# A change to a kernel

A Trainium2 kernel in raw Bass. Each change is traced through the code before it is run; then its result is given, and at the end why.

## The inputs

From the reference program:

~~~python
D_MODEL = 1024
BATCH = 1
SEQ = 512
DEPTH = 2
POOL_GROUPS = 4
POOL_WINDOWS = (2, 4, 8, 16)
POOL_WIDTH = 3 * D_MODEL // 8
POOL_GROUP_DIM = POOL_WIDTH // POOL_GROUPS
CONV_WIDTH = 3 * D_MODEL // 8
HEAD_DIM = 64
DIL_CONFIGS = ((128, 1), (512, 4), (2048, 16))
HEADS_PER_GROUP = 4
ATTN_HEADS = HEADS_PER_GROUP * len(DIL_CONFIGS)
ATTN_WIDTH = ATTN_HEADS * HEAD_DIM
ATTN_OUT_WIDTH = HEADS_PER_GROUP * HEAD_DIM
ROT_DIM = HEAD_DIM // 4
ROPE_THETA = 500000.0
QUERY_BLOCK = 128
N_BRANCHES = 3
IN_SPLITS = (POOL_WIDTH, CONV_WIDTH, CONV_WIDTH, CONV_WIDTH, ATTN_WIDTH, ATTN_WIDTH, ATTN_WIDTH, N_BRANCHES * D_MODEL)
IN_WIDTH = POOL_WIDTH + 3 * CONV_WIDTH + 3 * ATTN_WIDTH + N_BRANCHES * D_MODEL
MEM_LEN = 256
MEM_HEADS = 4
MEM_HEAD_DIM = D_MODEL // 8
MEM_WIDTH = MEM_HEADS * MEM_HEAD_DIM
D_FF = ((8 * D_MODEL // 3 + 127) // 128) * 128
CONV_K = 3
RMS_EPS = 1e-6
GRID_W = 64
CTX_LEN = 256
ROPE_THETA_2 = 10000.0
NORM_EPS = 1e-6
NEG_INF = -1e30
C_V = 64
def setup_inputs(seed=0):
    out = dict(first_inputs(seed))
    for name, value in second_inputs(seed + 1).items():
        if name != "x":
            out[name + "_2"] = value
    return out
def setup_inputs(seed=0):
    import zlib
    import numpy as np
    out = dict(_drawn_inputs(seed))
    spreads = {}
    factors = {'ada_b_2': 5.683,
     'norm_g_2': 3.206,
     'ab_sink_2': 64.0,
     'diff_lambda_2': 8.0,
     'diff_subln_g_2': 8.0,
     'mla_q_norm_g_2': 8.0,
     'mla_kv_norm_g_2': 7.593}
    for name, (base, spread) in spreads.items():
        noise = np.random.default_rng([zlib.crc32(name.encode()), seed]).standard_normal(out[name].shape)
        drawn = base * np.exp(spread * noise) if base else spread * noise
        out[name] = jnp.asarray(drawn.astype(out[name].dtype))
    for name, factor in factors.items():
        out[name] = (out[name] * factor).astype(out[name].dtype)
    return out
~~~

## The kernel

This version passes the check below. Parts that the changes do not touch are left out, as marked.

~~~python
from contextlib import ExitStack
import numpy as np
import concourse.bass as bass
from concourse import mybir
ALU = mybir.AluOpType
ACT = mybir.ActivationFunctionType
F32 = mybir.dt.float32
F32R = mybir.dt.float32r
BF16 = mybir.dt.bfloat16
I32 = mybir.dt.int32
AX_X = mybir.AxisListType.X
P = 128
# ... lines 13 to 22 left out
PG = 96
CW = 384
CT = CW // P
HD = 64
# ... lines 27 to 53 left out
class Counts:
# ... lines 55 to 60 left out
    def next(self, sem, k=1, view=""):
        key = (sem.name, view)
        self.here[key] = self.here.get(key, 0) + k
        return self.outer.get(key, 0) + self.here[key]
    def turn(self, what):
        return self.count(what) % 4
    def at(self, sem, k, view=""):
        return self.here.get((sem.name, view), 0) + k
    def count(self, what):
        n = self.here.get(what, 0)
# ... lines 71 to 75 left out
def two_blocks(nc, A, out):
    with ExitStack() as ctx:
# ... lines 78 to 107 left out
        sq = keep("sq", [P, 2, TC])
# ... lines 109 to 211 left out
        pt = ctx.enter_context(nc.psum_tensor("pt", [P, 2, 512], F32))
        ob = [ctx.enter_context(nc.psum_tensor(f"ob{i}", [P, 512], F32)) for i in range(2)]
        GATE = [sq[:, 0, 0:SEQ], sq[:, 1, 0:SEQ], ysum[:, 0:SEQ]]
# ... lines 215 to 225 left out
        def sem(name):
            return ctx.enter_context(nc.semaphore(name))
# ... lines 228 to 238 left out
        pt_free = sem("pt_free")
        act_step, dve_step = sem("act_step"), sem("dve_step")
# ... lines 241 to 277 left out
        ob_free = [sem(f"ob_free{i}") for i in range(2)]
# ... lines 279 to 285 left out
        s_tr, s_copied, s_pv = sem("s_tr"), sem("s_copied"), sem("s_pv")
# ... lines 287 to 290 left out
        def past(e, s):
            e.sem_inc(s, 1)
# ... lines 293 to 298 left out
        def bank(s, T, M=P):
# ... lines 300 to 305 left out
        def release(e, s, T):
            for i in (s,) if T <= 512 else (s % 2, s % 2 + 2):
                e.sem_inc(acc_free[i], 1)
# ... lines 309 to 334 left out
        def rows_of(W, l, k0, n, col, width=P, rows=P):
            w = W[bass.ds(l, 1), k0:k0 + n * rows, bass.ds(col, width)]
            return w.rearrange("o (k p) m -> p (o k) m", p=rows)
        def head(e, c):
            n = c.count("head")
            if n < len(slabs):
                s, (tiles, w, dmas) = n % RING, slabs[n]
                e.wait_ge(landed[s], c.next(landed[s], 16 * dmas))
                for rows, a, b in tiles:
                    e.activation(whi[0:rows, s, a:b, 0:w], wraw[0:rows, s, a:b, 0:w], ACT.Copy).then_inc(hi_ready, 1)
# ... lines 345 to 361 left out
        def slab(e, c, T, xh, xl, kts, M=P, fresh=0, free=True, c0=0, w0=0, ready=h_ready):
# ... lines 363 to 366 left out
            for j, (k, xk, rows) in enumerate(kts):
                if fresh:
                    e.wait_ge(ready, c.next(ready, fresh, view="slab"))
                for i in range(b):
                    cols = slice(c0 + i * n, c0 + i * n + n)
                    mm = mm3(e, bank(s, T, M)[:, i, :], whi[0:rows, w, k, w0:w0 + M], wlo[0:rows, w, k, w0:w0 + M],
                             xh[0:rows, xk, cols], xl[0:rows, xk, cols], j == 0, j == len(kts) - 1)
            mm.then_inc(slab_done, 1)
# ... lines 375 to 379 left out
        def give(e, sems):
            for s in sems:
                e.sem_inc(s, 1)
        def pe_stats(e, c, T):
            b, n = nb(T)
            e.wait_ge(pt_free, c.next(pt_free))
            for k in range(KT):
                e.wait_ge(sq_ready, c.next(sq_ready))
                for i in range(b):
                    mm = e.matmul(pt[:, i, 0:n], ones[:, :], sq[:, k % 2, i * n:i * n + n],
                                  start=k == 0, stop=k == KT - 1)
                mm.then_inc(sq_used, 1)
        def act_rstd(e, c, T, scale=1.0, to=None):
# ... lines 393 to 395 left out
            e.sem_inc(pt_free, 1)
            e.activation(r, r, ACT.Exp, scale=-0.5).then_inc(rstd_ready, 1)
        def pe_wave(e, c, T, xh, xl, M=P, fresh=1, free=True, stats=False):
# ... lines 399 to 403 left out
            if stats:
                e.wait_ge(pt_free, c.next(pt_free))
            b, n = nb(T)
            for w, s in at:
                for k in range(KT):
                    if s == at[0][1]:
                        if stats:
                            e.wait_ge(sq_ready, c.next(sq_ready))
                            e.matmul(pt[:, 0, 0:T], ones[:, :], sq[:, k % 2, 0:T], start=k == 0, stop=k == KT - 1)\
                             .then_inc(sq_used, 1)
                        e.wait_ge(h_ready, c.next(h_ready, fresh, view="slab"))
                    for i in range(b):
                        cols = slice(i * n, i * n + n)
                        mm = mm3(e, bank(s, T, M)[:, i, :], whi[:, w, k, 0:M], wlo[:, w, k, 0:M], xh[:, k, cols],
                                 xl[:, k, cols], k == 0, k == KT - 1)
                mm.then_inc(slab_done, 1)
        def act_boundary(e, c, g):
            for k in range(KT):
                e.wait_ge(x_ready, c.next(x_ready))
                e.activation(hh[:, k, 0:SEQ], xres[:, k, 0:SEQ], ACT.Copy, scale=g(k)).then_inc(h_hi, 1)
                e.wait_ge(sq_used, c.next(sq_used))
                e.activation(sq[:, k % 2, 0:SEQ], xres[:, k, 0:SEQ], ACT.Square).then_inc(sq_ready, 1)
# ... lines 426 to 444 left out
        def dve_scaled(e, c, to, s, M=P):
# ... lines 446 to 448 left out
            e.sem_inc(acc_free[s], 1)
        def act_prenorm(e, c, T, segs):
            for k in range(KT):
                e.wait_ge(x_ready, c.next(x_ready))
                e.wait_ge(sq_used, c.next(sq_used))
                e.activation(sq[:, k % 2, 0:T], xres[:, k, 0:T], ACT.Square).then_inc(sq_ready, 1)
# ... lines 455 to 457 left out
        def act_apply(e, c, hi, tiles, segs):
            for k in tiles:
                for a, b, _, B in segs:
                    e.wait_ge(t_ready, c.next(t_ready))
                    if B is None:
                        e.activation(hi[:, k, a:b], t2[:, k % 2, a:b], ACT.Copy).then_inc(h_hi, 1)
# ... lines 464 to 490 left out
        def pe_linear_y(e, c, T, xh, xl, kt, ready, ada=(), flush=False):
            kts = [(k, k, P) for k in range(kt)]
            def body(e, i):
                for j in range(2):
                    slab(e, c, T, xh, xl, kts, fresh=1 if ready and i + j == 0 else 0, ready=ready)
# ... lines 496 to 500 left out
        def act_linear_y(e, c, ada=(), flush=False, T=None, y=None):
            if y is not None:
                e.preload_act_table_set("natural_log_exp_and_others")
            for m in range(KT):
                head(e, c)
                passed(c)
                if y is not None:
# ... lines 508 to 510 left out
                    e.activation(ysum[:, 0:T] if m == 0 else sq[:, m % 2, 0:T], y[:, m, 0:T], ACT.Square)\
# ... lines 512 to 516 left out
        def dve_linear_y(e, c, T, y, first=True, last=True, ada=(), flush=False):
            def body(e, i):
                for j in range(2):
# ... lines 520 to 530 left out
                    if last and 2 <= m <= 6:
                        e.wait_ge(ysq_ready, c.next(ysq_ready, 2 if m == 2 else 1))
                        e.tensor_tensor(ysum[:, 0:T], ysum[:, 0:T], sq[:, (m - 1) % 2, 0:T], ALU.add).then_inc(ysq_used, 1)
# ... lines 534 to 541 left out
        def pe_postnorm(e, c, T):
            b, n = nb(T)
            e.wait_ge(pt_free, c.next(pt_free))
            e.wait_ge(ysum_ready, c.next(ysum_ready))
            for i in range(b):
                mm = e.matmul(pt[:, i, 0:n], ones[:, :], ysum[:, i * n:i * n + n], start=True, stop=True)
            mm.then_inc(ystat_done, 1)
        def pe_ynorm(e, c, T):
            b, n = nb(T)
            e.wait_ge(pt_free, c.next(pt_free))
            e.wait_ge(ysq_used, c.next(ysq_used, 5))
            for part, done in ((ysum, 0), (sq[:, 0, :], 7), (sq[:, 1, :], 1)):
                if done:
                    e.wait_ge(ysq_ready, c.next(ysq_ready, done))
                for i in range(b):
                    mm = e.matmul(pt[:, i, 0:n], ones[:, :], part[:, i * n:i * n + n], start=done == 0, stop=done == 1)
            mm.then_inc(ystat_done, 1)
# ... lines 559 to 580 left out
        ptf = pt[:, :, :].rearrange("p b n -> p (b n)")
        MX, NB, DEN, RD, ES, CF = 0, 4, 8, 12, 16, 24
        NB1, DEN1, RD1 = 34, 36, 38
        def scores_of(t, m):
            return acc[t["s"][m]][:, :, :].rearrange("p b n -> p (b n)")
        def instances(its):
            first, n = [], 0
            for t in its:
                first.append(n)
                n += len(t["maps"])
            return first, n
        def ends(tick):
            return tick and tick[3]
        def share(kt, n):
            return [(kt * i // n, kt * (i + 1) // n) for i in range(n)]
        def over(j, kt, n):
            return [(j, a, b, b == kt) for a, b in share(kt, n)]
        MAKES = ("rope", "plain", "v", "kv", "pool", "conv2", "feat")
        def jbank(s):
            return ob[1][:, :] if s is None else one(s)
        def jrelease(e, s):
            e.sem_inc(proj_free if s is None else acc_free[s], 1)
        def pe_flow(e, c, its, jobs, ticks, xh, xl, wide=False, extra=None):
            c0 = c.here.get("made", 0)
            first, total = instances(its)
            N, raws, fulls, combs = len(its), 0, 0, 0
            used, slot = [None, None], {}
            if its:
                take(e, c, acc_free + [pt_free])
            def ready(k):
                if c0 + k > c.at(s_ready, 0):
                    e.wait_ge(s_ready, c.next(s_ready, c0 + k - c.at(s_ready, 0)))
            def scores(n):
                side = [(n, m) for m in range(len(its[n]["maps"]))]
                if its[n].get("pair"):
                    if n % 2:
                        return
                    side = [(n, 0), (n + 1, 0)]
                for k, m in side:
                    b = its[k]["s"][m]
# ... lines 621 to 623 left out
                    used[b] = (its[k]["mask"] is not None, first[k] + m)
                pieces = len(its[n]["maps"][0])
                for p in range(pieces):
                    for x in range(3):
                        for k, m in side:
                            q_hi, q_lo, k_hi, k_lo, at = its[k]["maps"][m][p]
                            mm = e.matmul(scores_of(its[k], m)[:, at:at + k_hi.shape[-1]], q_lo if x == 2 else q_hi,
                                          k_lo if x == 1 else k_hi, start=x == 0, stop=x == 2)
                            if p == pieces - 1 and x == 2:
                                mm.then_inc(s_scores, 1)
            def values(j):
# ... lines 635 to 637 left out
                for i, cols in enumerate(j["tok"]):
                    tr = e.transpose(jbank(slot["s"])[:, i * j["n"]:i * j["n"] + j["n"]], j["raw"][j["r0"]:j["r0"] + j["n"], cols],
                                     ident[j["r0"]:j["r0"] + j["n"], j["r0"]:j["r0"] + j["n"]])
                tr.then_inc(s_vt, 1)
            def part(tick):
                j, k0, k1, last = tick
                t = jobs[j]
                if k0 == 0:
                    if t.get("fetch", True) and t["kind"] != "feat":
                        slot["work"] = weights(e, c)
                    slot["was"] = slot.get("s")
                    if wide:
                        slot["s"] = c.turn("slab")
                        claim(e, c, slot["s"], SEQ)
                    else:
                        slot["s"] = None
                        e.wait_ge(proj_free, c.next(proj_free))
                    if t.get("stats"):
                        e.wait_ge(pt_free, c.next(pt_free))
                s = slot["s"]
                if t["kind"] == "feat":
                    e.wait_ge(ob_free[0], c.at(ob_free[0], 1 + t["after"] - slot.get("pv", 0)))
                    for r in range(4):
                        mm = e.transpose(jbank(s)[:, r * P:r * P + P], t["src"][:, r, :], ident[:, :])
                    mm.then_inc(s_job, 1)
                    return
                w = slot["work"]
                cols = slice(t.get("c0", 0), t.get("c0", 0) + t["T"])
                for i, (k, xk, rows) in list(enumerate(t["kts"]))[k0:k1]:
                    if t.get("stats"):
                        e.wait_ge(sq_ready, c.next(sq_ready))
                        e.matmul(pt[:, 0, 0:SEQ], ones[:, :], sq[:, k % 2, 0:SEQ], start=k == 0, stop=k == KT - 1)\
                         .then_inc(sq_used, 1)
                    if t.get("fresh"):
                        e.wait_ge(h_ready, c.next(h_ready, t["fresh"], view="slab"))
                    mm = mm3(e, jbank(s)[0:t["M"], 0:t["T"]], whi[0:rows, w, k, 0:t["M"]], wlo[0:rows, w, k, 0:t["M"]],
                             xh[0:rows, xk, cols], xl[0:rows, xk, cols], i == 0, i == len(t["kts"]) - 1)
                if last:
                    mm.then_inc(slab_done if t.get("done", True) else s_job, 1)
            before = None
            for n in range(-1, max(N + 1, len(ticks))):
                tick = ticks[n + 1] if n + 1 < len(ticks) else None
                over_ = jobs[before[0]] if ends(before) else dict(kind="")
                vt = over_ if over_["kind"] in ("v", "kv") else None
                raws += vt is not None
                fulls += over_["kind"] in ("kv", "feat") or over_["kind"] == "plain" and not over_.get("rx")
                if n + 1 < N:
                    ready(its[n + 1]["need"])
# ... lines 686 to 691 stand in the diff
                        combs += 1
                        e.wait_ge(s_comb, c.at(s_comb, combs))
                        src = ysum
                    else:
                        e.wait_ge(s_probs, c.at(s_probs, first[n] + 1))
                        src = t2[:, n % 2, :]
                    if n:
                        e.wait_ge(s_copied, c.at(s_copied, n))
                    for j in range(len(t["v"])):
                        tr = e.transpose(ptf[:, j * P:j * P + P], src[:, j * P:j * P + P], ident[:, :])
# ... lines 702 to 717 stand in the diff
                    s, slot["s"] = slot["s"], slot["was"]
                    values(vt)
                    slot["s"] = s
                before = tick
                if extra and extra[0] == n:
                    extra[1]()
            c.keep("made", c0 + sum(j["kind"] in MAKES for j in jobs))
            for sem_, k in ((s_nb, total), (s_probs, total), (s_comb, combs), (s_copied, N), (s_raw, raws), (s_full, fulls)):
                c.next(sem_, k)
        def act_flow(e, c, its, jobs, ticks, wide=False, extra=None):
            first, total = instances(its)
            N, sums, raws, combs, dones, feats = len(its), 0, 0, 0, 0, 0
            def exps(n):
                t = its[n]
                w = len(t["v"]) * P
                if n and len(t["maps"]) == 2 and len(its[n - 1]["maps"]) == 1:
                    e.wait_ge(s_tr, c.at(s_tr, n))
                if n and len(its[n - 1]["maps"]) == 2:
                    e.wait_ge(s_comb, c.at(s_comb, combs))
                for m in range(len(t["maps"])):
                    e.wait_ge(s_nb, c.at(s_nb, first[n] + m + 1))
                    nb_, den = (NB + n % 4, DEN + n % 4) if m == 0 else (NB1 + n % 2, DEN1 + n % 2)
                    bias = small[:, nb_:nb_ + 1]
                    if t["sink"] is not None:
                        e.activation(small[:, ES + n % 4:ES + n % 4 + 1], sink[:, t["sink"]:t["sink"] + 1], ACT.Exp,
                                     bias=bias).then_inc(sink_ready, 1)
                    to = t2[:, n % 2 if len(t["maps"]) == 1 else m, 0:w]
                    src = to if t["mask"] is not None else scores_of(t, m)[:, t["c0"]:t["c0"] + w]
                    e.activation(to, src, ACT.Exp, bias=bias, scale=-1.0 if t["mask"] is not None else t["scale"],
                                 accum_out=small[:, den:den + 1]).then_inc(s_probs, 1)
# ... lines 748 to 762 stand in the diff
                if ends(before):
                    j = jobs[before[0]]
                    if j["kind"] in ("rope", "pool", "conv2") or j["kind"] == "plain" and j.get("rx"):
# ... lines 766 to 771 stand in the diff
                    if j["kind"] == "feat" or not j.get("done", True):
                        dones += 1
                        done = (s_job, c.at(s_job, dones))
                    else:
                        head(e, c)
                        done = (slab_done, c.next(slab_done))
                    A_ = jbank(s)
                    if j["kind"] in ("v", "kv"):
                        raws += 1
                        if not j.get("rx"):
                            if raws > 1:
                                e.wait_ge(s_vt, c.at(s_vt, raws - 1))
                            e.wait_ge(*done)
                            e.activation(j["raw"][0:j["M"], 0:j["T"]], A_[0:j["M"], 0:j["T"]], ACT.Copy).then_inc(s_raw, 1)
                        if j["kind"] == "kv":
                            e.activation(j["hi"], A_[0:j["span"], 0:j["T"]], ACT.Copy).then_inc(s_full, 1)
                    elif j["kind"] == "feat" or j["kind"] == "plain" and not j.get("rx"):
                        e.wait_ge(*done)
                        e.activation(j["hi"], A_[0:j["span"], 0:j["T"]], ACT.Copy).then_inc(s_full, 1)
# ... lines 791 to 793 left out
            for sem_, k in ((s_nb, total), (s_tr, N), (s_pv, N), (s_sum, sums), (s_vt, raws), (s_comb, combs), (s_job, dones)):
                c.next(sem_, k)
        def dve_flow(e, c, its, jobs, ticks, wide=False, extra=None):
            first, total = instances(its)
            N, his, fulls, vts, combs, dones, slots = len(its), 0, 0, 0, 0, 0, {}
            def col(k):
                return small[:, k:k + 1]
            def st(ins):
                ins.then_inc(dve_step, 1)
                e.wait_ge(dve_step, c.next(dve_step))
            def maxima(n, m):
                t = its[n]
                w, S = len(t["v"]) * P, scores_of(t, m)[:, t["c0"]:t["c0"] + len(t["v"]) * P]
                nb_ = col(NB + n % 4 if m == 0 else NB1 + n % 2)
                e.wait_ge(s_scores, c.at(s_scores, first[n] + m + 1))
                if t["mask"] is not None:
                    if n >= 2:
                        e.wait_ge(s_tr, c.at(s_tr, n - 1))
                    past(e, dve_past)
                    e.tensor_tensor_reduce(t2[:, n % 2, 0:w], S, t["mask"], -t["scale"], 3e38, ALU.add, ALU.min,
                                           nb_ if t["sink"] is None else col(MX + n % 2 * 2))\
                     .then_inc(s_nb if t["sink"] is None else dve_step, 1)
                    if t["sink"] is not None:
                        e.wait_ge(dve_step, c.next(dve_step))
                        e.tensor_tensor(nb_, col(MX + n % 2 * 2), nsink[:, t["sink"]:t["sink"] + 1], ALU.min).then_inc(s_nb, 1)
                else:
                    mx = col(MX + n % 2 * 2 + m)
                    st(e.tensor_reduce(mx, S, AX_X, ALU.max))
                    if t["sink"] is not None:
                        e.tensor_scalar(nb_, mx, -t["scale"], nsink[:, t["sink"]:t["sink"] + 1], ALU.mult,
                                        ALU.min).then_inc(s_nb, 1)
                    else:
                        e.tensor_scalar(nb_, mx, -t["scale"], None, ALU.mult).then_inc(s_nb, 1)
            def result(n):
                t = its[n]
                if t["sink"] is not None:
                    e.wait_ge(sink_ready, c.next(sink_ready))
                e.wait_ge(s_pv, c.at(s_pv, n + 1))
                if t["sink"] is not None:
                    st(e.tensor_tensor(col(DEN + n % 4), col(DEN + n % 4), col(ES + n % 4), ALU.add))
                if len(t["maps"]) == 1:
                    st(e.reciprocal(col(RD + n % 4), col(DEN + n % 4)))
                    e.tensor_scalar(t["dst"], ob[0][:, 0:t["dv"]], col(RD + n % 4), None, ALU.mult).then_inc(ob_free[0], 1)
                else:
                    st(e.tensor_scalar(t["dst"], ob[0][:, 0:t["dv"]], col(RD + n % 4), None, ALU.mult))
                    e.sem_inc(ob_free[0], 1)
                    st(e.tensor_tensor_reduce(o2[:, :], t["dst"], t["dst"], 1.0, 0.0, ALU.mult, ALU.add, t["ss"]))
            def combine(n):
                w, k = len(its[n]["v"]) * P, n % 2
                e.wait_ge(s_probs, c.at(s_probs, first[n] + 2))
                e.reciprocal(col(RD + n % 4), col(DEN + n % 4)).then_inc(dve_step, 1)
                e.reciprocal(col(RD1 + k), col(DEN1 + k)).then_inc(dve_step, 1)
                e.wait_ge(dve_step, c.next(dve_step, 2))
                st(e.tensor_scalar(col(CF + n % 4), col(RD1 + k), col(DEN + n % 4), small[:, 40:41], ALU.mult, ALU.mult))
                if n:
                    e.wait_ge(s_tr, c.at(s_tr, n))
                past(e, dve_past)
                e.scalar_tensor_tensor(out=ysum[:, 0:w], in0=t2[:, 1, 0:w], scalar=col(CF + n % 4), in1=t2[:, 0, 0:w],
                                       op0=ALU.mult, op1=ALU.add).then_inc(s_comb, 1)
                e.wait_ge(s_comb, c.at(s_comb, combs + 1))
            def turned(j, s):
                M, T, w, u = j["M"], j["T"], j["work"], j["t"]
                src = jbank(s)[0:M, 0:T]
                if j.get("rx"):
                    st(e.tensor_tensor(j["raw"][0:M, 0:T], src, rstd[0:M, 0:T], ALU.mult))
# ... lines 859 to 863 left out
                if not j.get("rx"):
                    jrelease(e, s)
                st(e.tensor_tensor(u[0:M, 0:T], u[0:M, 0:T], rope_s[0:M, 0:T], ALU.mult))
                e.tensor_tensor(w[0:M, 0:T], w[0:M, 0:T], u[0:M, 0:T], ALU.add).then_inc(s_sum, 1)
            def pooled(j, s):
                g, width, w = j["g"], POOL_W[j["g"]], j["work"][0:PG, :]
                st(e.tensor_tensor(ub[0:PG, g % 2, PAD:], jbank(s)[0:PG, :], rstd[0:PG, 0:SEQ], ALU.mult))
# ... lines 871 to 873 left out
                while shift < width:
                    dst = sa[0:PG, k % 2, :]
                    st(e.tensor_tensor(dst[:, PAD:], src[:, PAD:], src[:, PAD - shift:PAD + SEQ - shift], ALU.add))
                    src, shift, k = dst, 2 * shift, k + 1
# ... lines 878 to 884 left out
            def conv(j, s):
                i, w = j["i"], j["work"]
                def wcol(k):
                    return cur[:, 56 + k * CT + i:57 + k * CT + i]
                if j["kind"] == "conv0":
                    st(e.tensor_tensor(bx(i), halves(jbank(s)), halves(ysum[:, 0:SEQ]), ALU.mult))
                    jrelease(e, s)
                elif j["kind"] == "conv1":
                    st(e.tensor_tensor(halves(zc[:, i % 2, PAD:]), halves(jbank(s)), bx(i), ALU.mult))
                    jrelease(e, s)
                    st(e.tensor_scalar(w, zc[:, i % 2, PAD:], wcol(2), None, ALU.mult))
                    for k in (1, 0):
                        st(e.scalar_tensor_tensor(out=w, in0=zc[:, i % 2, PAD - 2 + k:PAD + SEQ - 2 + k], scalar=wcol(k),
                                                  in1=w, op0=ALU.mult, op1=ALU.add))
                    st(e.tensor_tensor(w, w, rstd[:, 0:SEQ], ALU.mult))
                else:
                    st(e.tensor_tensor(w, jbank(s), w, ALU.mult))
# ... lines 902 to 914 stand in the diff
                        his += 1
                        e.wait_ge(s_hi, c.at(s_hi, his))
                        e.tensor_tensor(j["lo"], j.get("arrange", same)(j["work"][0:j["span"], 0:j["T"]]), j["hi"].bitcast(F32),
                                        ALU.subtract).then_inc(s_ready, 1)
                        e.wait_ge(s_ready, c.next(s_ready))
                    elif j["kind"] in ("v", "kv"):
                        if j["kind"] == "kv":
                            fulls += 1
                            e.wait_ge(s_full, c.at(s_full, fulls))
                            e.tensor_tensor(j["lo"], j["raw"][0:j["span"], 0:j["T"]], j["hi"].bitcast(F32), ALU.subtract)\
                             .then_inc(dve_step, 1)
                        vts += 1
                        e.wait_ge(s_vt, c.at(s_vt, vts))
                        e.tensor_copy(j["v"], jbank(s)[:, 0:len(j["tok"]) * j["n"]].rearrange("p (t d) -> p t d", d=j["n"]))\
                         .then_inc(dve_step, 1)
                        e.wait_ge(dve_step, c.next(dve_step, 1 + (j["kind"] == "kv")))
                        jrelease(e, s)
                        e.sem_inc(s_ready, 1)
                        c.next(s_ready)
# ... lines 934 to 939 stand in the diff
                    if j["kind"] == "feat" or not j.get("done", True):
                        dones += 1
                        done = (s_job, c.at(s_job, dones))
                    else:
                        done = (slab_done, c.next(slab_done))
                    if j["kind"] == "feat" or j["kind"] == "plain" and not j.get("rx"):
                        fulls += 1
                        e.wait_ge(s_full, c.at(s_full, fulls))
                        e.tensor_tensor(j["lo"], jbank(s)[0:j["span"], 0:j["T"]], j["hi"].bitcast(F32), ALU.subtract)\
                         .then_inc(s_ready, 1)
                        e.wait_ge(s_ready, c.next(s_ready))
                        jrelease(e, s)
                    elif j["kind"] in ("v", "kv"):
                        if j.get("rx"):
                            e.wait_ge(*done)
                            e.tensor_tensor(j["raw"][0:j["M"], 0:j["T"]], jbank(s)[0:j["M"], 0:j["T"]], rstd[0:j["M"], 0:j["T"]],
                                            ALU.mult).then_inc(s_raw, 1)
                    else:
# ... lines 958 to 960 left out
                        elif j["kind"] == "plain":
                            st(e.tensor_tensor(j["work"][0:j["span"], 0:j["T"]], jbank(s)[0:j["span"], 0:j["T"]], rstd[0:j["span"], 0:j["T"]],
                                               ALU.mult))
                            jrelease(e, s)
                            e.sem_inc(s_sum, 1)
# ... lines 966 to 972 left out
            for sem_, k in ((s_scores, total), (s_tr, N), (s_pv, N), (s_probs, total), (s_hi, his), (s_full, fulls), (s_vt, vts),
                            (s_job, dones), (s_comb, combs)):
                c.next(sem_, k)
        def pe_features(e, c, src, nf, nt, normed=KT):
            take(e, c, [pt_free])
# ... lines 978 to 989 left out
        def act_features(e, c, hi, nf, nt, arrange=same):
            for f in range(nf):
                e.wait_ge(feat_done, c.next(feat_done))
                src = pt[:, f % 2, :] if nt == 4 else pt[:, :, 0:384]
                dst = hi[:, f, :] if nt == 4 else v3(hi[:, f, :], TC)
                e.activation(arrange(dst), (lambda a: a.rearrange("p (r i) -> p r i", r=4))(src) if arrange is not same else src,
                             ACT.Copy).then_inc(feat_hi, 1)
        def dve_features(e, c, hi, lo, nf, nt, arrange=same, normed=KT):
# ... lines 998 to 1011 left out
            give(e, [pt_free])
# ... lines 1013 to 1019 left out
        def pe_ada(e, c):
# ... lines 1021 to 1024 left out
            for j in range(2):
                k = n % 4 * 2 + j
                for rows in (whi, wlo):
                    mm = e.matmul(ob[1][0:4, :], sc4[:, k, :], rows[:, w, 4 * j:4 * j + 4, :].rearrange("p a m -> p (a m)"),
                                  start=k == 0 and rows is whi, stop=k == KT - 1 and rows is wlo)
            mm.then_inc(slab_done, 1)
# ... lines 1031 to 1033 left out
        def pe_ada_out(e, c):
# ... lines 1035 to 1038 left out
            for j in range(4):
                mm = e.matmul(ob[0][:, 2 * j:2 * j + 2], ada_row_at(n)[0:4, j * P:j * P + P], edge[0:4, 4, 1:3], start=True, stop=True)
            mm.then_inc(ada_out, 1)
# ... lines 1042 to 1049 left out
        def act_ada_row(e, c):
# ... lines 1051 to 1054 left out
            e.activation(ada_row_at(n)[0:4, :], ob[1][0:4, :], ACT.Copy).then_inc(ada_row, 1)
# ... lines 1056 to 1060 left out
        def dve_ada_out(e, c):
            n = c.count("ada_kept")
            e.wait_ge(ada_out, c.next(ada_out))
            e.tensor_scalar(mods[:, 8 * n:8 * n + 8], ob[0][:, 0:8], 1.0, None, ALU.mult).then_inc(ada_kept, 1)
        def pe_ffn(e, c, T, ah, al, fresh, units=False):
            for p, (_, n) in enumerate(FF_PARTS):
# ... lines 1067 to 1076 left out
        def act_ffn(e, c, T, conv, y, l=None):
# ... lines 1078 to 1080 left out
            for p, (_, n) in enumerate(FF_PARTS):
                def up(e, i):
                    for j in range(2):
                        for part in range(2):
                            head(e, c)
                            s = c.turn("acc")
                            if part == 0 and not conv:
# ... lines 1088 to 1090 left out
                                e.activation(v3(sq[:, j, 0:T], T), bank(s, T), ACT.Silu).then_inc(act_step, 1)
                                e.wait_ge(act_step, c.next(act_step))
                                e.sem_inc(silu_ready, 1)
# ... lines 1094 to 1096 left out
                        if conv:
                            act_ada(e, c)
                            e.wait_ge(conv_ready, c.next(conv_ready))
                            e.activation(sq[:, j, 0:T], t2[:, j, 0:T], ACT.Silu).then_inc(silu_ready, 1)
# ... lines 1101 to 1104 left out
        def dve_ffn(e, c, T, y, ah, al, conv, l=None):
# ... lines 1106 to 1109 left out
            for p, (u0, n) in enumerate(FF_PARTS):
                def up(e, i):
                    for j in range(2):
# ... lines 1113 to 1128 left out
                        if conv:
# ... lines 1130 to 1132 left out
                            e.tensor_tensor(w, zf[:, j, PAD:], sq[:, j, 0:T], ALU.mult).then_inc(dve_step, 1)
                            e.wait_ge(dve_step, c.next(dve_step))
                        else:
                            e.wait_ge(slab_done, c.next(slab_done))
                            e.wait_ge(silu_ready, c.next(silu_ready))
                            e.tensor_tensor(v3(w, T), bank(s1, T), v3(sq[:, j, 0:T], T), ALU.mult)\
# ... lines 1139 to 1152 left out
        def sp_ffn(e, c, l, up, down, ada=False):
            for p, (u0, n) in enumerate(FF_PARTS):
# ... lines 1155 to 1172 left out
        def _(sp):
# ... lines 1174 to 1176 left out
            for n, name in enumerate(NORMS):
# ... lines 1178 to 1188 left out
            for dst, name in ((ident, "ident"), (ones, "ones"), (edge, "edge"), (inv1, "inv1")):
                sp.dma_start(dst[:], A[name]).then_inc(loaded, 16)
# ... lines 1191 to 1231 left out
            for col in (1024, 1152):
                load(sp, c, [(0, P, rows_of(ab, 0, 0, KT, col))])
# ... lines 1234 to 1237 left out
            for dst, name in ((rope_c, "cos_ab"), (rope_s, "sin_ab")):
                sp.dma_start(dst[:, :], A[name]).then_inc(ctx_in, 16)
# ... lines 1240 to 1244 left out
            def heads_ab(e, t):
                for col in (512, 1280) + ((1792,) if t == 0 else ()):
                    load(e, c, [(0, P, rows_of(ab, 0, 0, KT, t * P + col))])
# ... lines 1248 to 1257 left out
            for dst, name in ((rope_c, "cos_c"), (rope_s, "sin_c")):
                sp.dma_start(dst[:, :], A[name]).then_inc(ctx_in, 16)
# ... lines 1260 to 1280 left out
        def one_each(jobs):
            return [None] + [(j, 0, len(t.get("kts", ())), True) for j, t in enumerate(jobs)]
        def tiles_1(j):
            def qk(hi, lo):
                return dict(kind="rope", rx=True, M=P, span=P, T=SEQ, hi=hi, lo=lo, arrange=by_residue, kts=K8, raw=sq[:, 0, :],
# ... lines 1286 to 1290 left out
            def values(g):
                v = tails[1][:, 2 * g:2 * g + 2, SEQ:TC].rearrange("p a (b i) -> p a b i", b=2)
                return dict(kind="v", rx=True, M=P, span=P, T=SEQ, n=P, r0=0, tok=[slice(r, SEQ, RES) for r in range(RES)], v=v,
                            raw=sq[:, 1, :], kts=K8)
# ... lines 1295 to 1307 left out
        def its_1(j):
            its = []
            for r in range(RES):
                for h in range(2):
                    rs = slice(h * HD, h * HD + HD)
                    cs, o = slice(r * P, r * P + P), P if r == 0 else 0
                    def q(g):
                        col = SEQ + r % 2 * P
                        return qh[rs, g, cs], qtail[rs, 2 * g + r // 2, col:col + P]
# ... lines 1317 to 1323 left out
                    n = len(its)
                    its.append(dict(maps=[keys], v=v, c0=o, mask=mask1[:, 3 - r:9 - r, :].rearrange("p b n -> p (b n)"), sink=None,
                                    scale=HD ** -0.5, dv=HD, dst=ot1[:, r, h * HD:h * HD + HD], s=(n % 2,), need=-3, need_v=0, pair=True))
            return its
        def ticks_1(j):
            return [(i, 0, KT, True) for i in range(6 if j else 7)]
        def jobs_mem(prologue):
# ... lines 1331 to 1334 left out
            def v(a):
                return dict(kind="v", M=P, span=P, T=CTX, c0=SEQ, n=P, r0=0, tok=[slice(i * P, i * P + P) for i in range(2)],
                            v=vm[:, a, :, :], raw=sq[:, 1, :], kts=K8)
            def feat(a):
                return dict(kind="feat", T=SEQ, span=P, src=otm[:, :, a * P:a * P + P], hi=ofh[:, a, :], lo=ofl[:, a, :], after=4 * a + 4)
# ... lines 1340 to 1344 left out
        def ticks_mem():
            f = (0, 0, 0, True)
            ticks = over(0, KT, 1) + over(1, KT, 1) + over(2, KT, 2) + over(3, KT, 1) + over(4, KT, 1) + [(5, 0, 0, True)]
            ticks += over(6, KT, 3) + over(7, KT, 1) + [(8, 0, 0, True)] + over(9, KT, 1) + [None, (10, 0, 0, True), None, None, None]
            return ticks + [(11, 0, 0, True)]
        def its_mem():
            needs = ((-2, -1), (1, 2), (4, 5), (8, 10))
            return [dict(maps=[[(qmh[:, a, r * P:r * P + P], qml[:, a, r * P:r * P + P], kmh[:, a, :], kml[:, a, :], 0)]],
                         v=[vm[:, a, i, :] for i in range(2)], c0=0, mask=None, sink=None, scale=P ** -0.5, dv=P,
                         dst=otm[:, r, a * P:a * P + P], s=(r % 2,), need=needs[a][0], need_v=needs[a][1])
# ... lines 1355 to 1359 left out
        def values_2(v, **more):
            return [dict(more, kind="v", M=P, span=P, T=SEQ, n=P, r0=0, tok=all_tok, v=v[:, 0:4, :], raw=sq[:, 1, :], done=False),
                    dict(more, kind="v", M=P, span=P, T=CTX, c0=SEQ, n=P, r0=0, tok=all_tok[0:2], v=v[:, 4:6, :], raw=sq[:, 1, :],
# ... lines 1363 to 1376 left out
        def ticks_ab():
            ticks, j = [None], 0
            for t in range(4):
                for span, tiles in ((10, 3 if t == 0 else 2), (8, 2 if t < 3 else 0)):
                    n = min(span, 6) if span == 8 else span
                    for i in range(tiles):
                        m = n * (i + 1) // tiles - n * i // tiles
                        long = (2 * m + 1) // 3
                        ticks += over(j, KT, long) + over(j + 1, KT, m - long)
                        j += 2
                    ticks += [None] * (span - (n if tiles else 0))
            return ticks
        def its_ab():
            def local(t, h, r):
# ... lines 1391 to 1402 left out
                return dict(maps=[keys], v=[vg[:, i, rs] for i in order], c0=256, mask=mask, sink=t + 4 * h, scale=HD ** -0.5,
                            dv=HD, dst=ot2[:, r, t * HD + h * 256:t * HD + h * 256 + HD], s=(h,), need=(0, 10, 18, 26)[t], pair=True)
            def diff(t, r):
# ... lines 1406 to 1410 left out
                return dict(maps=[keys(0), keys(1)], v=[v[:, i, :] for i in range(0 if r < 4 else 4, 6)], c0=0 if r < 4 else SEQ,
                            mask=None, sink=None, scale=HD ** -0.5, dv=P, dst=ot2[:, r, t * P + 512:t * P + 640], s=(0, 1),
                            ss=hss[:, t * 6 + r:t * 6 + r + 1], need=(6, 14, 22, 30)[t])
            its = []
            for t in range(4):
                its += [local(t, h, r) for r in range(6) for h in range(2)] + [diff(t, r) for r in range(6)]
            return its
# ... lines 1418 to 1420 left out
        def tiles_c(heads):
            out_ = []
            for h in heads:
                j = h % MH
                kv = dict(kind="kv", M=P, span=HD, n=HD, r0=HD, raw=sq[:, 1, 0:SEQ], kts=HKV)
                out_ += [dict(kind="rope", M=PG, span=PG, T=SEQ, hi=qch[0:PG, j, :], lo=qcl[0:PG, j, :], kts=HQ, work=head_w,
                              t=head_t, swap=swap(16, 8)),
                         dict(kv, T=SEQ, tok=all_tok, v=vc[:, j, 0:4, :], hi=kch[0:HD, j, 0:SEQ], lo=kcl[0:HD, j, 0:SEQ], done=False),
                         dict({**kv, 'raw': sq[:, 1, SEQ:TC]}, T=CTX, c0=SEQ, tok=all_tok[0:2], v=vc[:, j, 4:6, :], hi=kch[0:HD, j, SEQ:TC],
                              lo=kcl[0:HD, j, SEQ:TC], fetch=False)]
            return out_
        def ticks_c():
            ticks = [None]
            for h in range(C_HEADS - 2):
                ticks += over(3 * h, 3, 2) + over(3 * h + 1, 2, 1) + over(3 * h + 2, 2, 1)
            return ticks
        def its_c():
            return [dict(maps=[[(qch[0:PG, h % MH, r * P:r * P + P], qcl[0:PG, h % MH, r * P:r * P + P],
                                 kch[0:PG, h % MH, a:b], kcl[0:PG, h % MH, a:b], a) for a, b in ((0, SEQ), (SEQ, TC))]],
                         v=[vc[:, h % MH, n, :] for n in range(6)], c0=0, mask=None, sink=None, scale=PG ** -0.5, dv=HD,
                         dst=ot3[:, r, h * HD:h * HD + HD], s=(r % 2,), need=3 * (h - 1))
                    for h in range(C_HEADS) for r in range(4)]
        def done_1(e, c, j):
            take(e, c, [ob_free[0]])
            give(e, [ob_free[0]])
# ... lines 1446 to 1449 left out
        def _(pe):
            c = Counts()
            give(pe, acc_free + [pt_free, ob_free[0], proj_free])
            for s in (slab_done, sq_used, tr_done, pv_done):
                pe.sem_inc(s, 2)
# ... lines 1455 to 1466 left out
            for t, n in enumerate(PAR_ROWS):
# ... lines 1468 to 1484 left out
            def layer(e, l):
# ... lines 1486 to 1498 left out
                def gates(e, m):
# ... lines 1500 to 1513 left out
                    for o, ks in zip((acc[s % 2][:, 0, :], acc[s % 2][:, 1, :]), KBC):
                        for n, (k, xk, _) in enumerate(ks):
                            mm = mm3(e, o, whi[:, w, k, :], wlo[:, w, k, :], bih[:, xk, :], bil[:, xk, :], n == 0,
                                     n == len(ks) - 1)
                    mm.then_inc(slab_done, 1)
# ... lines 1519 to 1536 left out
            take(pe, c, [ob_free[0]])
            give(pe, [ob_free[0]])
# ... lines 1539 to 1557 left out
            take(pe, c, [ob_free[0]])
            give(pe, [ob_free[0]])
# ... lines 1560 to 1574 left out
        def _(act):
# ... lines 1576 to 1584 left out
            act.sem_inc(cond_ready, 1)
            act.activation(sc4[:, :, 0:2], scT[:, :, :], ACT.Copy).then_inc(sc_hi, 1)
# ... lines 1587 to 1590 left out
            act.sem_inc(tables_ready, 1)
            for _ in range(2):
                head(act, c)
            for k in range(KT):
                act.wait_ge(lt_out, k + 1)
                act.wait_ge(sq_used, c.next(sq_used))
                act.activation(sq[:, k % 2, 0:CTX], xres[:, k, SEQ:TC], ACT.Square).then_inc(sq_ready, 1)
            act.wait_ge(sq_used, c.next(sq_used, KT, view="all"))
            act_rstd(act, c, CTX, to=rstd[:, SEQ:TC])
            def layer(e, l):
# ... lines 1601 to 1610 left out
                for g in range(4):
                    c.turn("acc")
                    e.wait_ge(sum_ready, c.next(sum_ready))
                    e.activation(bih[0:PG, g, :], t2[0:PG, g % 2, 0:SEQ], ACT.Copy).then_inc(bi_hi, 1)
                def gates(e, m):
# ... lines 1616 to 1625 left out
                    e.activation(hh[:, m, SEQ:TC], t2[:, m % 2, SEQ:TC], ACT.Copy).then_inc(h_hi, 1)
# ... lines 1627 to 1677 left out
        def _(dve):
# ... lines 1679 to 1687 left out
            for t, n in enumerate(PAR_ROWS):
# ... lines 1689 to 1713 left out
            def layer(e, l):
                e.sem_inc(zone_free, 1)
# ... lines 1716 to 1728 left out
                e.sem_inc(gains_ready, 1)
# ... lines 1730 to 1734 left out
                def st(ins):
                    ins.then_inc(dve_step, 1)
                    e.wait_ge(dve_step, c.next(dve_step))
# ... lines 1738 to 1745 left out
                for g in range(4):
# ... lines 1747 to 1749 left out
                    st(e.tensor_scalar(w, one(s)[0:PG, :], cur[0:PG, 65 + g:66 + g], None, ALU.mult))
                    e.sem_inc(acc_free[s], 1)
                    e.sem_inc(sum_ready, 1)
# ... lines 1753 to 1757 left out
                def gates(e, m):
                    e.scalar_tensor_tensor(out=t2[:, m % 2, SEQ:TC], in0=xres[:, m, SEQ:TC], scalar=gain(32)(m),
                                           in1=rstd[:, SEQ:TC], op0=ALU.mult, op1=ALU.mult).then_inc(t_ready, 1)
                    for b in range(3):
# ... lines 1762 to 1765 left out
                        e.sem_inc(acc_free[s], 1)
# ... lines 1767 to 1775 left out
                    e.sem_inc(acc_free[sa_], 1)
# ... lines 1777 to 1805 left out
            dve.sem_inc(zone_free, 1)
            turned(dve, SEQ, 2, lt_out)
            dve.sem_inc(zone_free, 1)
# ... lines 1809 to 1813 left out
            def modulation(l):
                for s in range(2):
                    for a in range(2):
                        M = [mod[:, (6 * l + 3 * a + i) * KT:(6 * l + 3 * a + i + 1) * KT, s] for i in range(3)]
# ... lines 1818 to 1829 left out
            dve.sem_inc(lam_in, 1)
# ... lines 1831 to 1838 left out
            dve.sem_inc(neg_ready, 1)
            dve_flow(dve, c, its_ab(), jobs_ab(), ticks_ab())
            dve.sem_inc(ss_ready, 1)
# ... lines 1842 to 1848 left out
            dve.sem_inc(zone_free, 1)
            modulation(1)
            dve_prenorm(dve, c, segs_2(0))
            for j in range(5):
# ... lines 1853 to 1859 left out
                step(dve.tensor_tensor(sq[:, 0, 0:T], lat[:, j, 0:T], lat[:, j, 0:T], ALU.mult))
                step(dve.tensor_tensor(ysum[:, 0:T], ysum[:, 0:T], sq[:, 0, 0:T], ALU.add))
                if j in (2, 4):
                    dve.sem_inc(ysum_ready, 1)
# ... lines 1864 to 1880 left out
def constants():
# ... lines 1882 to 1902 left out
    for g, w in enumerate(POOL_W):
# ... lines 1904 to 1934 left out
~~~

## The check

Each version is built for the chip and then run in the instruction-level simulator with its race detector on. The run must end, and the outputs must be finite and agree with the reference within bounds. A version can fail by a data race, a semaphore race, a deadlock, NaN or inf, wrong values, a read of memory that it has not written, or a refusal by the build. The simulator fills memory that was never written with NaN and refuses most reads of bytes that still belong to an earlier tile. The race detector takes semaphore waits and drains, with what follows from them, as order. Queue order serves between TensorE's matmuls and transposes, except in the row-tile case below; on another engine it does not order a compute instruction's write after an earlier compute instruction's read, whatever the distance. It also counts as data races, when nothing orders them, two engines on one PSUM bank and 32-partition quadrant, reads included; two matmuls from different row tiles of one tiling mode into one bank and quadrant; and two Pool instructions in which different Q7 cores both read or both write the same 16 partitions, the cores being counted from each operand's start partition. A wait on an engine's compute instruction covers its earlier compute instructions. Most reads of SBUF or PSUM bytes last written under another tensor's name are refused, padding included.

## Change 1, to the kernel above

~~~diff
--- before.py
+++ after.py
@@ -686,6 +686,16 @@
                     scores(n + 1)
                 if vt and not (wide and tick):
                     values(vt)
+                if 1 <= n <= N:
+                    t = its[n - 1]
+                    ready(t.get("need_v", t["need"]))
+                    e.wait_ge(s_copied, c.at(s_copied, n))
+                    e.wait_ge(ob_free[0], c.next(ob_free[0]))
+                    slot["pv"] = n
+                    for j, vj in enumerate(t["v"]):
+                        mm = e.matmul(ob[0][:, 0:t["dv"]], sq[:, 0, j * P:j * P + P], vj, start=j == 0,
+                                      stop=j == len(t["v"]) - 1)
+                    mm.then_inc(s_pv, 1)
                 if 0 <= n < N:
                     t = its[n]
                     if len(t["maps"]) == 2:
@@ -702,16 +712,6 @@
                     tr.then_inc(s_tr, 1)
                 if n == N - 1 and N:
                     give(e, acc_free)
-                if 1 <= n <= N:
-                    t = its[n - 1]
-                    ready(t.get("need_v", t["need"]))
-                    e.wait_ge(s_copied, c.at(s_copied, n))
-                    e.wait_ge(ob_free[0], c.next(ob_free[0]))
-                    slot["pv"] = n
-                    for j, vj in enumerate(t["v"]):
-                        mm = e.matmul(ob[0][:, 0:t["dv"]], sq[:, 0, j * P:j * P + P], vj, start=j == 0,
-                                      stop=j == len(t["v"]) - 1)
-                    mm.then_inc(s_pv, 1)
                 if tick:
                     part(tick)
                 if vt and wide and tick:
@@ -748,15 +748,6 @@
             before = None
             for n in range(-1, max(N + 1, len(ticks))):
                 tick = ticks[n + 1] if n + 1 < len(ticks) else None
-                if 1 <= n <= N:
-                    w = len(its[n - 1]["v"]) * P
-                    e.wait_ge(s_tr, c.at(s_tr, n))
-                    if n >= 2:
-                        e.wait_ge(s_pv, c.at(s_pv, n - 1))
-                    e.activation(sq[:, 0, 0:w], ptf[:, 0:w], ACT.Copy).then_inc(s_copied, 1)
-                    if n == N:
-                        e.wait_ge(s_copied, c.next(s_copied, N))
-                        e.sem_inc(pt_free, 1)
                 if n + 1 < N:
                     exps(n + 1)
                     combs += len(its[n + 1]["maps"]) == 2
@@ -766,6 +757,15 @@
                         sums += 1
                         e.wait_ge(s_sum, c.at(s_sum, sums))
                         e.activation(j["hi"], j.get("arrange", same)(j["work"][0:j["span"], 0:j["T"]]), ACT.Copy).then_inc(s_hi, 1)
+                if 0 <= n < N:
+                    w = len(its[n]["v"]) * P
+                    e.wait_ge(s_tr, c.at(s_tr, n + 1))
+                    if n:
+                        e.wait_ge(s_pv, c.at(s_pv, n))
+                    e.activation(sq[:, 0, 0:w], ptf[:, 0:w], ACT.Copy).then_inc(s_copied, 1)
+                    if n == N - 1:
+                        e.wait_ge(s_copied, c.next(s_copied, N))
+                        e.sem_inc(pt_free, 1)
                 if ends(tick):
                     j = jobs[tick[0]]
                     s = c.turn("acc") if wide else None
@@ -902,13 +902,11 @@
                     jrelease(e, s)
                     e.sem_inc(s_sum, 1)
             before = None
-            for n in range(-1, max(N + 2, len(ticks))):
+            for n in range(-1, max(N + 1, len(ticks))):
                 tick = ticks[n + 1] if n + 1 < len(ticks) else None
                 if n + 1 < N:
                     for m in range(len(its[n + 1]["maps"])):
                         maxima(n + 1, m)
-                if 0 <= n - 2 < N:
-                    result(n - 2)
                 if ends(before):
                     j, s = jobs[before[0]], slots[before[0]]
                     if j["kind"] in ("rope", "pool", "conv2") or j["kind"] == "plain" and j.get("rx"):
@@ -934,6 +932,8 @@
                 if n + 1 < N and len(its[n + 1]["maps"]) == 2:
                     combine(n + 1)
                     combs += 1
+                if 1 <= n <= N:
+                    result(n - 1)
                 if ends(tick):
                     j = jobs[tick[0]]
                     s = slots[tick[0]] = c.turn("slab") if wide else None
~~~

### Trace

1. Hunks in order.
 - `pe_flow`: the values block PV(n-1) moves ahead of the transposes tr(n). It touches `s_copied`, `ob_free[0]`, `s_ready`, `slot["pv"]`, `ob[0]`, `sq[:, 0]`, `s_pv`.
 - `act_flow`: the copy of `ptf` to `sq[:, 0]` was copy(n-1) before `exps(n + 1)`. It becomes copy(n) after `exps` and the `j["hi"]` write, with the waits re-indexed and `pt_free` raised at n = N-1.
 - `dve_flow`: the range shrinks from N+2 to N+1. `result(n - 2)` before the job section becomes `result(n - 1)` after `combine`.
 No new name, shape or operand appears.

2. Copy and its waits. Old trip n: `wait s_tr >= n`, `s_pv >= n-1`, copy(n-1). New trip n: `s_tr >= n+1`, `s_pv >= n`, copy(n). For a given instance k the waits are unchanged: `s_tr` k+1 and, for k of at least 1, `s_pv` k.
 - k=0: `s_tr` 1 only.
 - k=1: `s_tr` 2 and `s_pv` 1.
 - k=N-1: `s_tr` N, `s_pv` N-1, then the wait for `s_copied` N and `pt_free`.
 PV(k-1) has thus read `sq[:, 0]` before copy(k) overwrites it, and tr(k) has filled `ptf`. With N=0 the guard `0 <= n < N` skips the block.

3. Does tr(n) still keep off `ptf` while ACT reads it? tr(n) waits `s_copied >= n`, so copy(n-1) is complete. PV(n-1), now in front, waits for the same value. The bank of `pt` is never shared by two engines at once. `ob[0]`: PV(n-1) takes one `ob_free[0]`, raised by result(n-2), or the initial give for PV(0). Result(n-1) waits `s_pv >= n`. That pairing did not move.

4. Is there a cycle among the three queues? New trip n:
 - PE: scores(n+1), values(vt) where a v or kv job has ended, PV(n-1), tr(n), part.
 - ACT: exps(n+1), hi, copy(n), job.
 - DVE: maxima(n+1), lo, combine(n+1), result(n-1), job.
 PV(n-1) needs copy(n-1), which is ACT trip n-1, and result(n-2), which is DVE trip n-1. tr(n) needs `s_probs` of n (ACT trip n-1) or `s_comb` of n (DVE trip n-1). Copy(n) needs tr(n) and PV(n-1), both PE trip n. Result(n-1) needs PV(n-1).
 - Trip 0: PE issues scores(1) and tr(0), ACT exps(1) and copy(0), DVE maxima(1).
 - Trip 1: PV(0) finds `s_copied` 1 and the initial token, then tr(1); DVE result(0).
 - Trip 2: PV(1) takes result(0)'s token.
 - Trip N: PV(N-1), result(N-1).
 Every edge goes to an earlier trip or to an earlier place in the same trip.

5. The special waits for two-map instances. `exps(n+1)` of a two-map instance behind a single one waits `s_tr` n+1, which is tr(n). PE reaches tr(n) after PV(n-1), whose needs come from trip n-1, so no ring forms unless PV also waits for something behind `exps(n+1)`. Its other wait is `ready(t.get("need_v", t["need"]))`. In `its_ab` there is no `need_v`, and `need` was met at the scores. `combine(n+1)` waits `s_tr` n+1 and sits before result(n-1); tr(n) needs only result(n-2) through PV(n-1). That closes too.

6. `need_v` elsewhere. `its_1` asks 0, meaning jobs of an earlier flow. `its_mem` asks -1, 2, 5, 10. PV(12) is in PE trip 13 and needs ten jobs. Job 9 is tick 12, hence PE trip 11, and its v section is DVE trip 12 at the latest. Job 8, a feat, is tick 11, DVE trip 10. Both precede trip 13. PV(8), trip 9, needs five; job 4 is tick 5, PE trip 4.

7. The feat wait: `c.at(ob_free[0], 1 + t["after"] - slot.get("pv", 0))`. The part still follows PV in its trip, so `pv` has the old value and the target is base + 1 + after. Feats stand at ticks 6, 11, 14 and 18, that is trips 5, 10, 13 and 17. Taking the four `after` values as 4, 8, 12 and 16 in order (the list is not printed in full), they need result(3), (7), (11) and (15), now in DVE trips 4, 8, 12 and 16. All are earlier. `otm` is read behind that wait.

8. `t2`, the riskiest SBUF reuse. For the unmasked single-map case `exps(n+1)` writes `t2[:, (n+1) % 2]`, last read by tr(n-1). The old code got that order from copy(n-1)'s wait for `s_tr >= n` just above it in the same trip. Is it lost now that exps comes first? Copy(n-1) is in ACT trip n-1 with `s_tr >= n`, still ahead of `exps(n+1)`. For n=1, `exps(2)` follows copy(0) with `s_tr` 1, so tr(0) is done. Masked instances wait in `maxima` for `s_tr >= n-1`, and two-map ones wait `s_comb` or `s_tr`, untouched.

9. The small columns. result(n-1) now comes after maxima(n+1) and combine(n+1).
 - `RD + (n+1) % 4` and `RD + (n-1) % 4` differ, likewise `DEN`.
 - `maxima(n+1)` overwrites `NB + (n+1) % 4`, read by exps(n-3). Result(n-2) in trip n-1 has waited for `s_pv` n-1, which lies behind exps(n-3).
 - `ES` of k is rewritten by exps(k+4), after `s_nb` of k+4, issued when result(k+2) is past; the `st` wait inside covers result(k)'s read.
 - `sink_ready` is counted by result in instance order, as before.

10. Loop ends. The last result is at n=N and `range(-1, max(N + 1, ...))` contains N. For ab, N=72 and there are 73 ticks, so n runs to 72 with result(71). For mem, N=16 and 19 ticks run n to 18, so the ending section after tick 18 is kept. With N=0, n still reaches len(ticks)-1. Lines 966 to 972 and 791 to 793, which may hold `extra`, are left out; `pe_flow`, whose `extra` is printed, already had the bound `max(N + 1, len(ticks))`, so a matching index is not lost.

11. Early `pt_free`. It is raised after the wait for `s_copied` N, when the last reader of `ptf` is finished and all transposes are done. A stats job taking it sooner meets an idle bank. `acc_free` is still given after tr(N-1).

12. Weighing. Neither a ring nor an unordered pair appears: each block keeps its own waits and only its place on the queue changes. The riskiest access is `exps(n+1)` overwriting `t2[:, (n+1) % 2]` ahead of the copy; it is closed by `e.wait_ge(s_tr, c.at(s_tr, n + 1))` of the preceding trip. The residue is the unprinted `extra` bodies and bank waits. The forecast is a pass.

Verdict before the run: it passes the check (chance of passing: 86 in 100).

### Result

The version passed the check. It also gave the right result on a Trainium2 chip.

## Why change 1 passed

A near version failed with a data race:

~~~text
PsumBankConflict: PSUM bank conflict (core 0): DVE READ(ob0) and the earlier PE WRITE(ob0) both use PSUM bank 6, partitions 0-31, and nothing orders them: the earlier instruction is PE instruction #448 and engine DVE is only synchronized with PE instructions through #436.
Prior Instruction I-3357 :  PE Matmult out=[dt.float32@ob0_set+256:[[512, 128], [1, 64]]] in=[dt.float32@tails1_96_set+1472:[[6144, 128], [1, 64]], dt.float32@sq_67_set+640:[[1536, 128], [1, 128]]] start_tensor_calc=False stop_tensor_calc=True tile_size=(128, 128) tile_position=(0, 0)  update:S[s_pv]++1
[cut]
~~~

From that version to this one (the hunks that bear on the fault; 6 others are left out):

~~~diff
--- before.py
+++ after.py
@@ -597,6 +597,4 @@
             return [(j, a, b, b == kt) for a, b in share(kt, n)]
         MAKES = ("rope", "plain", "v", "kv", "pool", "conv2", "feat")
-        def pv_of(n, dv):
-            return ob[0][:, n % 2 * 2 * P:n % 2 * 2 * P + dv]
         def jbank(s):
             return ob[1][:, :] if s is None else one(s)
@@ -689,4 +687,14 @@
                 if vt and not (wide and tick):
                     values(vt)
+                if 1 <= n <= N:
+                    t = its[n - 1]
+                    ready(t.get("need_v", t["need"]))
+                    e.wait_ge(s_copied, c.at(s_copied, n))
+                    e.wait_ge(ob_free[0], c.next(ob_free[0]))
+                    slot["pv"] = n
+                    for j, vj in enumerate(t["v"]):
+                        mm = e.matmul(ob[0][:, 0:t["dv"]], sq[:, 0, j * P:j * P + P], vj, start=j == 0,
+                                      stop=j == len(t["v"]) - 1)
+                    mm.then_inc(s_pv, 1)
                 if 0 <= n < N:
                     t = its[n]
@@ -705,13 +713,4 @@
                 if n == N - 1 and N:
                     give(e, acc_free)
-                if 1 <= n <= N:
-                    t = its[n - 1]
-                    ready(t.get("need_v", t["need"]))
-                    e.wait_ge(s_copied, c.at(s_copied, n))
-                    e.wait_ge(ob_free[0], c.at(ob_free[0], max(1, n - 1)))
-                    for j, vj in enumerate(t["v"]):
-                        mm = e.matmul(pv_of(n - 1, t["dv"]), sq[:, 0, j * P:j * P + P], vj, start=j == 0,
-                                      stop=j == len(t["v"]) - 1)
-                    mm.then_inc(s_pv, 1)
                 if tick:
                     part(tick)
@@ -836,7 +834,7 @@
                 if len(t["maps"]) == 1:
                     st(e.reciprocal(col(RD + n % 4), col(DEN + n % 4)))
-                    e.tensor_scalar(t["dst"], pv_of(n, t["dv"]), col(RD + n % 4), None, ALU.mult).then_inc(ob_free[0], 1)
+                    e.tensor_scalar(t["dst"], ob[0][:, 0:t["dv"]], col(RD + n % 4), None, ALU.mult).then_inc(ob_free[0], 1)
                 else:
-                    st(e.tensor_scalar(t["dst"], pv_of(n, t["dv"]), col(RD + n % 4), None, ALU.mult))
+                    st(e.tensor_scalar(t["dst"], ob[0][:, 0:t["dv"]], col(RD + n % 4), None, ALU.mult))
                     e.sem_inc(ob_free[0], 1)
                     st(e.tensor_tensor_reduce(o2[:, :], t["dst"], t["dst"], 1.0, 0.0, ALU.mult, ALU.add, t["ss"]))
~~~

The place most easily broken is `ob[0]`: PE writes each values product there, DVE reads it, and both now sit elsewhere in their queues. `e.wait_ge(ob_free[0], c.next(ob_free[0]))` moved with the matmul. PV(n-1) is the flow's n-th such wait, so it needs the initial token and n-1 results: result(n-2) has finished reading. In the other direction, result(n-1) waits `s_pv` for n.

The near version split the bank by `pv_of`: odd instances start at column 256, even ones at 0. It waited only for `c.at(ob_free[0], max(1, n - 1))`, hence for result(n-3). PV(n-1) could then write one half while result(n-2) read the other. The columns are disjoint, but the bank is one.

The message fits: the PE write is `ob0_set+256`, 64 wide, and updates `s_pv`; DVE is synchronized only through #436, short of #448. The DVE instruction is not named in what is printed; it is likely the preceding instance's `tensor_scalar` from `pv_of`.

The deciding rule is that two engines on one PSUM bank and 32-partition quadrant must be ordered, whatever the columns. The message applies it, and the Trainium skill's PSUM page states it for the chip.

The copy stays sound too: each instance keeps its `s_tr` and `s_pv` counts.

The trace in hindsight. The forecast was right. Step 3 decided it: it paired PV(n-1) with result(n-2) through `ob_free[0]`, the pairing the near version loosened. Step 12 ranked `t2` as the riskiest access; that reuse is closed as stated.

Step 9 is false at "issued when result(k+2) is past". `maxima(k+4)` runs in DVE trip k+3, ahead of that trip's result(k+2); only result(k+1) is past. That still covers result(k), so the conclusion stands.

Step 7 rested on the job list being in order, and step 10 on unprinted `extra` bodies. The passing run settles both doubts for this version.

To carry over. When a PSUM producer and its consumer move within their queues, count which read the producer's wait covers. Splitting a bank by columns does not allow a looser wait between two engines.
